# A change to a kernel

A Trainium2 kernel in raw Bass. Each change is traced through the code before it is run; then its result is given, and at the end why.

## The inputs

From the reference program:

~~~python
D_MODEL = 1024
BATCH = 1
SEQ = 256
DEPTH = 1
DEC_BATCH = 1
DEC_SEQ = 1024
PAST_LEN = 128
D_MIX = D_MODEL
POOL_WIDTH = D_MIX // 2
POOL_WINDOWS = (2, 4, 8, 16)
POOL_GROUP = POOL_WIDTH // len(POOL_WINDOWS)
MLSTM_WIDTH = D_MIX - POOL_WIDTH
MLSTM_HEADS = 4
MLSTM_HEAD_DIM = MLSTM_WIDTH // MLSTM_HEADS
CHUNK = 128
N_GATE_COLS = 4 * MLSTM_HEADS
OFF_POOL = 0
OFF_Q = OFF_POOL + POOL_WIDTH
OFF_K = OFF_Q + MLSTM_WIDTH
OFF_V = OFF_K + MLSTM_WIDTH
OFF_O = OFF_V + MLSTM_WIDTH
OFF_G = OFF_O + MLSTM_WIDTH
P_IN = OFF_G + N_GATE_COLS
N_GROUPS = 4
EXPERTS_PER_GROUP = 8
N_EXPERTS = N_GROUPS * EXPERTS_PER_GROUP
TOP_K_INNER = 2
D_EXPERT = D_MODEL // 2
MOE_BLOCK = 128
EPS = 1e-6
kernel_name = "hymba_pool_mlstm_hmoe_encoder"
_drawn_inputs = setup_inputs
def setup_inputs(seed: int = 0) -> dict:
    key = jax.random.key(seed)
    ks = jax.random.split(key, 20)
    f32 = jnp.float32
    nrm = lambda k, shape, s: jax.random.normal(k, shape, f32) * s
    H = MLSTM_HEADS
    i_bias = nrm(ks[6], (DEPTH, 2 * H), 0.1)
    f_bias = jnp.tile(jnp.linspace(3.0, 6.0, H, dtype=f32), 2)[None, :] + nrm(ks[7], (DEPTH, 2 * H), 0.1)
    return {
        "x_prompt": nrm(ks[0], (BATCH, SEQ, D_MODEL), 1.0),
        "x_sample": nrm(ks[1], (DEC_BATCH, DEC_SEQ, D_MODEL), 1.0),
        "norm1_g": 1.0 + nrm(ks[2], (DEPTH, D_MODEL), 0.05),
        "w_in": nrm(ks[3], (DEPTH, D_MODEL, P_IN), D_MODEL ** -0.5),
        "pool_w": nrm(ks[4], (DEPTH, len(POOL_WINDOWS), POOL_GROUP, POOL_GROUP), POOL_GROUP ** -0.5),
        "pool_scale": 1.0 + nrm(ks[5], (DEPTH, POOL_WIDTH), 0.1),
        "gate_b": jnp.concatenate([i_bias, f_bias], axis=-1),
        "head_norm_g": 1.0 + nrm(ks[8], (DEPTH, MLSTM_WIDTH), 0.05),
        "w_out": nrm(ks[9], (DEPTH, D_MIX, D_MODEL), D_MIX ** -0.5),
        "norm2_g": 1.0 + nrm(ks[10], (DEPTH, D_MODEL), 0.05),
        "router_group_w": nrm(ks[11], (DEPTH, D_MODEL, N_GROUPS), D_MODEL ** -0.5),
        "router_group_b": nrm(ks[12], (DEPTH, N_GROUPS), 0.01),
        "router_expert_w": nrm(ks[13], (DEPTH, D_MODEL, N_GROUPS, EXPERTS_PER_GROUP), D_MODEL ** -0.5),
        "router_expert_b": nrm(ks[14], (DEPTH, N_GROUPS, EXPERTS_PER_GROUP), 0.01),
        "expert_w_gate": nrm(ks[15], (DEPTH, N_EXPERTS, D_MODEL, D_EXPERT), D_MODEL ** -0.5),
        "expert_w_up": nrm(ks[16], (DEPTH, N_EXPERTS, D_MODEL, D_EXPERT), D_MODEL ** -0.5),
        "expert_w_down": nrm(ks[17], (DEPTH, N_EXPERTS, D_EXPERT, D_MODEL), D_EXPERT ** -0.5),
        "final_norm_g": 1.0 + nrm(ks[18], (D_MODEL,), 0.05),
    }
def setup_inputs(seed=0):
    import zlib
    import numpy as np
    out = dict(_drawn_inputs(seed))
    spreads = {}
    factors = {'router_group_b': 3.399, 'router_expert_b': 3.554}
    for name, (base, spread) in spreads.items():
        noise = np.random.default_rng([zlib.crc32(name.encode()), seed]).standard_normal(out[name].shape)
        drawn = base * np.exp(spread * noise) if base else spread * noise
        out[name] = __import__('jax').numpy.asarray(drawn.astype(out[name].dtype))
    for name, factor in factors.items():
        out[name] = (out[name] * factor).astype(out[name].dtype)
    return out
~~~

## The kernel

This version passes the check below. Parts that the changes do not touch are left out, as marked.

~~~python
from contextlib import ExitStack
import numpy as np
import concourse.bass as bass
from concourse import mybir
F32 = mybir.dt.float32
F32R = mybir.dt.float32r
BF16 = mybir.dt.bfloat16
I32 = mybir.dt.int32
ALU = mybir.AluOpType
ACT = mybir.ActivationFunctionType
AX = mybir.AxisListType
P = 128
KB = 1024
EPS = 1e-6
MASKED = -1e30
def build(nc, x_prompt, x_sample, norm1_g, w_in, pool_w, pool_scale, gate_b, head_norm_g, w_out,
# ... lines 17 to 20 left out
    T = S0 + S1
    NT = T // P
    C0 = S0 // P
    KD = D // P
    NG = pool_w.shape[1]
    WINDOWS = (2, 4, 8, 16)
    H = head_norm_g.shape[1] // P
# ... lines 28 to 30 left out
    E = GR * EPG
    F = expert_w_gate.shape[3]
    KF = F // P
    NL = GR + E
# ... lines 35 to 37 left out
    xn2_dram = nc.dram_tensor("xn2_scratch", (T, D), F32).ap()
    y_dram = nc.dram_tensor("expert_rows", (2 * T + P, D), F32).ap()
    list_dram = nc.dram_tensor("row_lists", (E * CAP, 1), I32).ap()
    pooled_dram = nc.dram_tensor("pooledT", (PW, T), F32).ap()
    ogate_dram = nc.dram_tensor("ogateT", (MW, T), F32).ap()
    def tokens(t, a, b):
        return (a[0, t * P:(t + 1) * P, :] if t < C0 else b[0, (t - C0) * P:(t - C0 + 1) * P, :])
    base = (nc.sbuf_base + 63) // 64 * 64
    top = [base]
    def at(name, off, shape, dt):
        return nc.alloc_sbuf_tensor_at(name, shape, dt, offset=off)
    def const(name, shape, dt=F32):
        size = int(np.prod(shape[1:])) * (2 if dt == BF16 else 4)
        off = top[0]
        top[0] += (size + 31) // 32 * 32
        return at(name, off, shape, dt)
    ident = const("ident", [P, P])
    identb = const("identb", [P, P], BF16)
    maskb = const("maskb", [P, 2, P], BF16)
# ... lines 57 to 63 stand in the diff
    hgain = const("hgain", [P, H])
    gbias = const("gbias", [64, 2])
    rw = const("rw", [P, KD, NL])
    rbias = const("rbias", [P, NL])
    ramp_i = const("ramp_i", [P, EPG + E], I32)
    ramp = const("ramp", [P, EPG])
    ebase = const("ebase", [P, E])
# ... lines 71 to 82 stand in the diff
    mlast = const("mlast", [64, NT])
    rgs = const("rgs", [P, NT, GR])
    rd21 = const("rd21", [P, NT])
    wts = const("wts", [P, 4, NT])
    chosen = const("chosen", [P, NT, E], BF16)
    half_steps = const("half_steps", [1, 4], I32)
    R0 = (top[0] + 63) // 64 * 64
    X0 = R0
    xT_hi = at("xT_hi", X0, [P, KD, T], F32R)
    xT_lo = at("xT_lo", X0 + 40 * KB, [P, KD, T], F32R)
    W0 = X0 + 80 * KB
    w_hi = at("w_hi", W0, [P, 4, KD, P], F32R)
    w_lo = at("w_lo", W0 + 16 * KB, [P, 4, KD, P], F32R)
    w_st = at("w_st", W0 + 32 * KB, [P, 2, KD, P], F32)
    Q0 = W0 + 40 * KB
    qT = at("qT", Q0, [P, H, T], F32)
    kT = at("kT", Q0 + 20 * KB, [P, H, T], F32)
    v = at("v", Q0 + 40 * KB, [P, NT, H, P + 1], F32)
# ... lines 101 to 107 left out
    xn = at("xn", A0 + 12 * KB, [P, 2, D], F32)
    g1_b = at("g1_b", A0 + 20 * KB, [P, D], F32)
    junk = at("junk", A0 + 24 * KB, [P, D], F32)
    g_i, g_f, g_e, g_b, g_m = (at(n, A0 + 5 * KB * i, [64, T], F32)
                               for i, n in enumerate(("g_i", "g_f", "g_e", "g_b", "g_m")))
    V0 = Q0 + 40 * KB + 4 * NT * H * (P + 1)
    ev = at("ev", V0, [P, 4, 512], F32)
    END = V0 + 8 * KB
    assert END <= nc.sbuf_usable_end, (END, nc.sbuf_usable_end, R0)
    h_fb = at("h_fb", X0, [P, 2, NT, MW], F32)
    wo_hi = at("wo_hi", X0 + 40 * KB, [P, KD, D], F32R)
    state = at("state", X0 + 72 * KB, [P, 2, H, P + 1], F32)
    dn = at("dn", X0 + 77 * KB, [P, 2, 2], F32)
    rdn = at("rdn", X0 + 77 * KB + 64, [P, 2, 2], F32)
    wo_lo = at("wo_lo", W0, [P, KD, D], F32R)
# ... lines 123 to 129 stand in the diff
        c_off[0] += (int(np.prod(shape[1:])) * 4 + 31) // 32 * 32
        return at(name, off, shape, dt)
    mixf = cbuf("mixf", [P, 2, KD, P])
    mix_hi = cbuf("mix_hi", [P, 2, KD, P], F32R)
    mix_lo = cbuf("mix_lo", [P, 2, KD, P], F32R)
    xn2T = cbuf("xn2T", [P, KD, P])
    x1 = at("x1", END - 4 * NT * D, [P, NT, D], F32)
    g2_b = at("g2_b", X0 + 72 * KB, [P, D], F32)
    og = at("og", X0 + 76 * KB, [P, 2, H, P], F32)
    xn2 = at("xn2", W0 + 32 * KB, [P, 2, D], F32)
    sq_c = at("sq_c", X0 + 36 * KB, [P, D], F32)
    assert c_off[0] <= END - 4 * NT * D
    m_off = [X0]
# ... lines 143 to 163 left out
    gf_b = at("gf_b", X0, [P, D], F32)
    f_y = at("f_y", X0 + 4 * KB, [P, NT, 2, D], F32)
    f_sq = at("f_sq", X0 + (4 + 8 * NT) * KB, [P, D], F32)
    psum = nc.alloc_psum_tensor("psum", [P, 8, 512], F32)
# ... lines 168 to 170 left out
    with ctx:
        ctx.enter_context(nc.allow_non_contiguous_dma(reason="one word to a partition"))
        def sem(name):
            return ctx.enter_context(nc.semaphore(name))
        consts_in, g1_in, list_set = sem("consts_in"), sem("g1_in"), sem("list_set")
        x_load = [sem(f"x_load{i}") for i in range(3)]
        w_load = [sem(f"w_load{i}") for i in range(2)]
        ev_out = [sem(f"ev_out{i}") for i in range(4)]
        pool_step, consts_done, bias_zero, edges_done, gate_slot_zero = (
            sem(n) for n in ("pool_step", "consts_done", "bias_zero", "edges_done", "gate_slot_zero"))
        sq_done, root_done, xn_done, xt_ready, xhi_done, xlo_done = (
            sem(n) for n in ("sq_done", "root_done", "xn_done", "xt_ready", "xhi_done", "xlo_done"))
# ... lines 183 to 193 stand in the diff
        g2_in = sem("g2_in")
        xc_in = [sem(f"xc_in{i}") for i in range(2)]
        hsum_done, hss_done, hroot_done, hrecip_done, hn_done, hT_ready, mixf_done, mixhi_done, mixlo_done = (
            sem(n) for n in ("hsum_done", "hss_done", "hroot_done", "hrecip_done", "hn_done", "hT_ready", "mixf_done",
                             "mixhi_done", "mixlo_done"))
        out_ready, x1_done, x1root_done, xn2_done, xn2T_ready, xn2T_done, logits_ready, logits_taken = (
            sem(n) for n in ("out_ready", "x1_done", "x1root_done", "xn2_done", "xn2T_ready", "xn2T_done", "logits_ready",
                             "logits_taken"))
        xn2_out = [sem(f"xn2_out{i}") for i in range(2)]
        list_out = [sem(f"list_out{i}") for i in range(2)]
        chosen_done, rank_ready, slots_done, count_ready, rounds_done, wexp_done, wts_done = (
            sem(n) for n in ("chosen_done", "rank_ready", "slots_done", "count_ready", "rounds_done", "wexp_done",
                             "wts_done"))
        e_load = [sem(f"e_load{i}") for i in range(NST)]
        row_load = [sem(f"row_load{i}") for i in range(2)]
        gx_load = [sem(f"gx_load{i}") for i in range(2)]
        ehi_done, elo_done, piece_used, row_done, rows_copied, ext_ready, exhi_done, exlo_done = (
            sem(n) for n in ("ehi_done", "elo_done", "piece_used", "row_done", "rows_copied",
                             "ext_ready", "exhi_done", "exlo_done"))
        sg_done, h_ready, ht_ready, hthi_done, htlo_done, y_left, y_right, y_out, row_step = (
            sem(n) for n in ("sg_done", "h_ready", "ht_ready", "hthi_done", "htlo_done", "y_left", "y_right", "y_out",
                             "row_step"))
        f_in = [sem(f"f_in{i}") for i in range(NT)]
        f_out, gf_in, f_sum, f_root, f_done = sem("f_out"), sem("gf_in"), sem("f_sum"), sem("f_root"), sem("f_done")
        pool_past = sem("pool_past")
        dve_step, act_step = sem("dve_step"), sem("act_step")
        block = ctx.enter_context(nc.Block())
        U, G, O, K, Q, VV = 0, NG, NG + 1, NG + 1 + H, NG + 1 + 2 * H, NG + 1 + 3 * H
        NSL = VV + H
# ... lines 223 to 229 stand in the diff
                proj += [(kind, first + c, s) for c in range(count)]
                if kind == "o" and s < 2:
                    mixer_after[len(proj) - 1] = (2 * s, 2 * s + 1)
        NPROJ = len(proj)
        last_use = {m: n + 1 for n, (_, m, _) in enumerate(proj)}
        def act_results(n):
            return sum(kind in "ukq" for kind, _, _ in proj[:n])
# ... lines 237 to 249 left out
        for n, (kind, m, s) in enumerate(proj):
# ... lines 251 to 259 left out
        NU = 4 * NT
        def unit(n):
            step, pair, d = n // 4, n // 2 % 2, n % 2
# ... lines 263 to 269 left out
        def wait(eng, s, value):
            if not isinstance(value, int) or value >= 1:
                eng.wait_ge(s, value)
# ... lines 273 to 286 left out
        def _(sp):
            def slice_in(m):
                if m >= 2:
                    sp.wait_ge(wlo_done, m - 1)
                if m == G:
                    sp.wait_ge(gate_slot_zero, 1)
                    for blk in range(4):
                        c = GATES + H * blk
                        sp.dma_start(w_st[:, m % 2, :, 32 * blk:32 * blk + H],
                                     w_in[0, :, c:c + H].rearrange("(p k) n -> p k n", k=KD)).then_inc(w_load[m % 2], 16)
# ... lines 297 to 311 left out
            ):
                sp.dma_start(dst, src).then_inc(consts_in, 16)
            sp.wait_ge(bias_zero, 1)
            for d in range(2):
                for kind in range(2):
                    c = kind * 2 * H + d * H
                    sp.dma_start(gbias[32 * d:32 * d + H, kind:kind + 1],
                                 gate_b[0:1, c:c + H].rearrange("a h -> h a")).then_inc(consts_in, 16)
# ... lines 320 to 330 left out
            sp.wait_ge(h_done, NU)
            sp.wait_ge(state_done, NU)
            sp.dma_start(g2_b[:, :], norm2_g[0:1, :].broadcast_to([P, D])).then_inc(g2_in, 16)
# ... lines 334 to 341 left out
            def piece_in(piece, src, d2):
                number, slot, _, _ = piece
                wait(sp, elo_done, number - NST + 1)
                dst = e_st[:, slot, :, :]
                sp.dma_start(dst if d2 else dst.rearrange("p a n -> p (a n)"), src).then_inc(e_load[slot], 16)
# ... lines 347 to 371 left out
            last = 2 * n_half - 1
# ... lines 373 to 375 left out
            sp.dma_start(gf_b[:, :], final_norm_g.rearrange("(a d) -> a d", a=1).broadcast_to([P, D])).then_inc(gf_in, 16)
            for t in range(NT):
                for k in range(2):
                    sp.dma_start(f_y[:, t, k, :], y_dram[k * T + t * P:k * T + (t + 1) * P, :]).then_inc(f_in[t], 16)
# ... lines 380 to 384 left out
        def _(pool):
# ... lines 386 to 389 left out
            for t in range(3):
                x_in_tile(t)
                if t == 0:
                    pool.dma_start(g1_b[:, :], norm1_g[0:1, :].broadcast_to([P, D])).then_inc(g1_in, 16)
            pool.memset(gbias[:, :], 0.0).then_inc(bias_zero, 1)
            pool.memset(ident[:, :], 0.0).then_inc(pool_step, 1)
            pool.memset(epsc[:, :], EPS).then_inc(consts_done, 1)
            pool.memset(onec[:, :], 1.0).then_inc(consts_done, 1)
            pool.wait_ge(pool_step, 1)
            pool.affine_select(out=ident[:, :], in_=ident[:, :], compare_op=ALU.not_equal, fill=1.0, base=0,
                               pattern=[[-1, P]], channel_multiplier=1).then_inc(consts_done, 1)
            for t in range(3, NT):
# ... lines 402 to 411 stand in the diff
                pool.affine_select(out=maskb[:, d, :], in_=maskb[:, d, :], compare_op=ALU.is_ge, fill=MASKED, base=0,
# ... lines 413 to 422 stand in the diff
                for j in range(w // 2 - 1):
                    pool.memset(edge[:, g, 15 - j:16 - j], w / (j + 1 + w // 2)).then_inc(edges_done, 1)
            pool.iota(rowval[:, :, :], pattern=[[T, 2], [P, NT]], base=0, channel_multiplier=1).then_inc(consts_done, 1)
            pool.iota(sentinel[:, :], pattern=[[0, E * CAP // 80 // P], [1, P]], base=2 * T,
# ... lines 427 to 433 stand in the diff
            for i, (kind, c, s) in enumerate(ring):
                a, n = SEGS[s]
                dram = ogate_dram if kind == "o" else pooled_dram
                pool.wait_ge(ev_full, i + 1)
                pool.dma_start(dram[c * P:(c + 1) * P, a:a + n], ev[:, i % 4, 0:n]).then_inc(ev_out[i % 4], 16)
            pool.wait_ge(list_set, 16)
            for t in order:
                pool.wait_ge(h_done, complete_after(t))
                pool.tensor_tensor(h_fb[:, 0, t, :], h_fb[:, 0, t, :], h_fb[:, 1, t, :], ALU.add).then_inc(hsum_done, 1)
# ... lines 443 to 448 left out
            for i, t in enumerate(order):
# ... lines 450 to 458 left out
            def list_in(i, b):
                wait(pool, rows_copied, i - 1)
                wait(pool, ext_ready, i - 1)
# ... lines 462 to 494 left out
        @block.tensor
        def _(pe):
            def product3(out, a, b, start, stop):
                (a_hi, a_lo), (b_hi, b_lo) = a, b
# ... lines 499 to 504 stand in the diff
                    pe.wait_ge(xlo_done, t - 1)
                for k in range(KD):
                    last = pe.transpose(psum[:, 4 + 2 * (t % 2) + k // 4, (k % 4) * P:(k % 4 + 1) * P],
                                        xn[:, t % 2, k:D:KD], ident[:, :])
                last.then_inc(xt_ready, 1)
            pe.wait_ge(consts_done, 3)
            for t in range(4):
                x_transposes(t)
            def mix_pooled(g):
                pe.wait_ge(pooled, g + 1)
                for s in range(len(SEGS)):
# ... lines 516 to 521 left out
                    for col, seq, m in parts:
                        first = pos[seq] + a + col - (S0 if seq else 0)
                        last = pe.matmul(out[:, col:col + m], wpool[:, g, :], u_ext[:, g, first:first + m],
                                         start=True, stop=True)
                    last.then_inc(mixer_ready, 1)
            pe.wait_ge(consts_in, 16 * 11)
            for n, (kind, m, s) in enumerate(proj):
# ... lines 529 to 532 left out
                for k in range(KD):
                    last = product3(psum[:, n % 4, 0:length], (w_hi[:, m % 4, k, :], w_lo[:, m % 4, k, :]),
                                    (xT_hi[:, k, a:a + length], xT_lo[:, k, a:a + length]), k == 0, k == KD - 1)
                last.then_inc(proj_ready, 1)
                if n < NT - 4:
                    x_transposes(4 + n)
                for g in mixer_after.get(n, ()):
                    mix_pooled(g)
                if kind == "o" and n + 1 < NPROJ and proj[n + 1][0] == "k":
# ... lines 542 to 554 stand in the diff
                n = NPROJ + t
                if t == 0:
                    pe.wait_ge(wlo_done, NSL)
                bank_free(pe, n)
                for k in range(KD):
                    tok = slice(t * P, (t + 1) * P)
                    last = product3(psum[:, n % 4, :], (xT_hi[:, k, tok], xT_lo[:, k, tok]),
                                    (w_hi[:, :, k, :], w_lo[:, :, k, :]), k == 0, k == KD - 1)
                last.then_inc(proj_ready, 1)
            def unit_scores(n):
                step, pair, d, ck = unit(n)
# ... lines 566 to 573 stand in the diff
                    last = pe.matmul(psum[:, 4 * d, (2 + hh_) * P:(3 + hh_) * P], kT[:, h, tok], qT[:, h, tok],
                                     start=True, stop=True)
                last.then_inc(kq_ready, 1)
# ... lines 577 to 603 stand in the diff
            pe.wait_ge(v_ones, 1)
            pe.wait_ge(state_zero, 1)
            pe.wait_ge(cols_done, 1)
            unit_scores(0)
            for n in range(NU):
                if n + 1 < NU:
                    unit_scores(n + 1)
                unit_rows(n)
            def h_transposes(i):
# ... lines 613 to 615 left out
                for k in range(H):
                    last = pe.transpose(psum[:, 4, k * P:(k + 1) * P], h_fb[:, 0, order[i], k * P:(k + 1) * P],
                                        ident[:, :])
                last.then_inc(hT_ready, 1)
            def out_rows(t, half):
                if half == 0:
# ... lines 622 to 624 left out
                for k in range(KD):
                    c = slice(half * 512, (half + 1) * 512)
                    last = product3(psum[:, 2 * (t % 2) + half, :], (mix_hi[:, t % 2, k, :], mix_lo[:, t % 2, k, :]),
                                    (wo_hi[:, k, c], wo_lo[:, k, c]), k == 0, k == KD - 1)
                if half == 1:
                    last.then_inc(out_ready, 1)
            def xn2_transposes(t):
# ... lines 632 to 634 left out
                for k in range(KD):
                    last = pe.transpose(psum[:, 5 + k // 4, (k % 4) * P:(k % 4 + 1) * P], xn2[:, t % 2, k:D:KD],
                                        ident[:, :])
                last.then_inc(xn2T_ready, 1)
            def router(t, ranks_read):
# ... lines 640 to 644 left out
                for k in range(KD):
                    last = pe.matmul(psum[:, 7, 0:NL], xn2T[:, k, :], rw[:, k, :], start=(k == 0), stop=(k == KD - 1))
                last.then_inc(logits_ready, 1)
            def ranks(t):
                pe.wait_ge(chosen_done, t + 1)
                for t2 in range(t):
                    pe.matmul(psum[:, 7, 64:64 + E], onesb[:, :], chosen[:, t2, :], start=(t2 == 0), stop=False)
# ... lines 652 to 658 stand in the diff
            for t in range(NT + 3):
                if 0 <= t - 3 < NT and t != NT + 1:
                    ranks(t - 3)
                if t < NT:
                    out_rows(t, 0)
# ... lines 664 to 675 left out
            for t in range(NT):
                last = pe.matmul(psum[:, 7, 128:128 + E], onesb[:, :], chosen[:, t, :], start=(t == 0), stop=(t == NT - 1))
            last.then_inc(count_ready, 1)
            def ex_transposes(i, b):
                pe.wait_ge(gx_load[b], slot_loads(i, b))
                wait(pe, exlo_done, i)
                for k in range(KD):
                    last = pe.transpose(psum[:, 2 + k // 4, (k % 4) * P:(k % 4 + 1) * P], gx[:, b, k:D:KD], ident[:, :])
                last.then_inc(ext_ready, 1)
            def gate_up(i, b):
                pe.wait_ge(exlo_done, i + 1)
                wait(pe, h_ready, i)
                for c in range(8):
                    number, _, r, _ = gu_piece(i, c)
                    pe.wait_ge(elo_done, number + 1)
                    for kk in range(2):
                        k = 2 * (c // 2) + kk
                        last = product3(psum[:, c % 2, :], (ex_hi[:, b, k, :], ex_lo[:, b, k, :]),
                                        (e_hi[:, r, kk, :], e_lo[:, r, kk, :]), k == 0, k == KD - 1)
                    last.then_inc(piece_used, 1)
            def down(piece, i):
                pe.wait_ge(htlo_done, i + 1)
                wait(pe, y_left, i)
                wait(pe, y_right, i)
                for c in range(4):
                    number, _, r, _ = piece(c)
                    pe.wait_ge(elo_done, number + 1)
                    for half in range(2):
                        last = product3(psum[:, 4 + half, :], (ht_hi[:, c, :], ht_lo[:, c, :]),
                                        (e_hi[:, r, half, :], e_lo[:, r, half, :]), c == 0, c == 3)
                    last.then_inc(piece_used, 1)
            def h_turn(i):
                pe.wait_ge(h_ready, i + 1)
                for k in range(KF):
                    last = pe.transpose(psum[:, 6, k * P:(k + 1) * P], hh[:, k:F:KF], ident[:, :])
                last.then_inc(ht_ready, 1)
# ... lines 712 to 728 left out
        def _(act):
            steps = [0]
            def link(ins):
                steps[0] += 1
                ins.then_inc(act_step, 1)
                act.wait_ge(act_step, steps[0])
            def w_part(m):
# ... lines 736 to 738 left out
                act.activation(w_hi[:, m % 4, :, :], w_st[:, m % 2, :, :], ACT.Copy).then_inc(whi_done, 1)
# ... lines 740 to 749 left out
            def take(n):
                kind, m, s = proj[n]
                a, length = SEGS[s]
                src = psum[:, n % 4, 0:length]
                if kind != "g":
                    act.wait_ge(proj_ready, n + 1)
                if kind == "u":
                    act.wait_ge(pads_zero, 1)
                    parts = [(0, pos[0], S0), (S0, pos[1], length - S0)] if s == 0 else [(0, pos[1] + a - S0, length)]
                    for col, first, w in parts:
                        ins = act.activation(u_ext[:, m, first:first + w], src[:, col:col + w], ACT.Copy)
                    ins.then_inc(act_took, 1)
                elif kind == "o":
                    i = place["o", m - O, s]
                    ring_slot(i)
                    act.activation(ev[:, i % 4, 0:length], src, ACT.Sigmoid).then_inc(ev_full, 1)
# ... lines 766 to 771 stand in the diff
                if s == len(SEGS) - 1 and m + 4 < NSL:
                    w_part(m + 4)
                if kind == "o" and m == O + 1 and s == 0:
                    act.wait_ge(g_abs, 1)
                    act.activation(g_e[:, :], g_e[:, :], ACT.Exp).then_inc(g_exp, 1)
                    act.wait_ge(g_exp, 1)
                    act.activation(g_e[:, :], g_e[:, :], ACT.Ln, bias=onec[0:64, :], scale=1.0).then_inc(g_ln, 1)
                for g in mixer_after.get(n, ()):
                    for s2 in range(len(SEGS)):
# ... lines 781 to 783 left out
                        act.activation(ev[:, i % 4, 0:SEGS[s2][1]], psum[:, 4 + (3 * g + s2) % 4, 0:SEGS[s2][1]],
                                       ACT.Copy, scale=pscale[:, g:g + 1]).then_inc(ev_full, 1)
            act.wait_ge(consts_done, 2)
            for t in range(NT):
# ... lines 788 to 791 left out
                act.activation(stat[:, 1, t:t + 1], stat[:, 0, t:t + 1], ACT.Sqrt, bias=epsc[:, :],
                               scale=1.0 / D).then_inc(root_done, 1)
# ... lines 794 to 799 left out
            take(1)
            x_part(NT - 1)
            for n in range(2, NPROJ):
                take(n)
            act.wait_ge(turned, 1)
# ... lines 805 to 816 stand in the diff
                act.wait_ge(proj_ready, NPROJ + t + 1)
                src = psum[:, (NPROJ + t) % 4, :].rearrange("p (h n) -> p h n", h=H)
                if t == 0:
                    act.wait_ge(v_ones, 1)
                act.activation(v[:, t, 0:H - 1, 0:P], src[:, 1:H, :], ACT.Copy)
                act.activation(v[:, t, H - 1, 0:P], src[:, 0, :], ACT.Copy).then_inc(v_took, 1)
            for i in range(4):
                act.wait_ge(ev_out[i], 16 * len(ring[i::4]))
            act.wait_ge(cols_done, 1)
            def head_squares(i):
                t = order[i]
                act.wait_ge(hsum_done, i + 1)
                for h in range(H):
# ... lines 830 to 833 left out
            for n in range(NU):
                step, pair, d, ck = unit(n)
                while squared < NT and complete_after(order[squared]) + 5 <= n:
                    head_squares(squared)
                    squared += 1
                act.wait_ge(kq_ready, n + 1)
                if n >= 2:
                    act.wait_ge(kv_ready, n - 1)
# ... lines 842 to 848 stand in the diff
                    act.wait_ge(s_done, n - 1)
                for hh_ in range(2):
                    r = d * H + 2 * pair + hh_
                    ins = act.activation(wgt[:, d, hh_, :], psum[:, 4 * d + 1, hh_ * P:(hh_ + 1) * P], ACT.Exp,
                                         bias=cols[:, ck, 0, r:r + 1])
                ins.then_inc(wgt_done, 1)
                if n % 4 == 3 and step < KD:
                    i = step
                    act.wait_ge(wo_load[i % 2], 16 * (i // 2 + 1))
                    act.activation(wo_hi[:, i, :], w_st[:, i % 2, :, :].rearrange("p k n -> p (k n)"),
                                   ACT.Copy).then_inc(wohi_done, 1)
            def head_roots(first, stop):
                act.wait_ge(hss_done, stop)
                act.activation(hstat[:, 1, first:stop, :], hstat[:, 0, first:stop, :], ACT.Sqrt, bias=epsc[:, :],
                               scale=1.0 / P).then_inc(hroot_done, 1)
            def norm_heads(i):
# ... lines 865 to 867 left out
                for h in range(H):
                    ins = act.activation(h_fb[:, 0, t, h * P:(h + 1) * P], h_fb[:, 0, t, h * P:(h + 1) * P], ACT.Copy,
                                         scale=hstat[:, 1, i, h:h + 1])
                ins.then_inc(hn_done, 1)
            def mix_hi_part(i):
# ... lines 873 to 875 left out
                act.activation(mix_hi[:, i % 2, :, :], mixf[:, i % 2, :, :], ACT.Copy).then_inc(mixhi_done, 1)
            def second_root(i):
# ... lines 878 to 881 left out
                act.activation(stat[:, 3, i:i + 1], stat[:, 2, i:i + 1], ACT.Sqrt, bias=epsc[:, :],
                               scale=1.0 / D).then_inc(x1root_done, 1)
# ... lines 884 to 898 left out
            act.wait_ge(h_done, NU)
# ... lines 900 to 912 left out
            act.activation(rd21[:, :], rd21[:, :], ACT.Exp).then_inc(wexp_done, 1)
            def hi_part(piece):
                number, slot, r, loads = piece
                act.wait_ge(e_load[slot], 16 * loads)
                wait(act, piece_used, number - NRG + 1)
                act.activation(e_hi[:, r, :, :], e_st[:, slot, :, :], ACT.Copy).then_inc(ehi_done, 1)
# ... lines 919 to 924 left out
            def ht_hi_part(i):
                act.wait_ge(ht_ready, i + 1)
                act.activation(ht_hi[:, :, :], psum[:, 6, :].rearrange("p (k n) -> p k n", k=KF),
                               ACT.Copy).then_inc(hthi_done, 1)
            def y_half(i, b, whole):
                act.wait_ge(piece_used, whole)
                act.activation(yo[:, b, 0:512], psum[:, 4, :], ACT.Copy).then_inc(y_left, 1)
            def silu(i):
                act.wait_ge(piece_used, gu_piece(i, 7)[0] + 1)
                wait(act, h_ready, i)
# ... lines 935 to 969 left out
            for t in range(NT):
# ... lines 971 to 974 left out
                act.activation(wts[:, 3, t:t + 1], wts[:, 2, t:t + 1], ACT.Sqrt, bias=epsc[:, :],
                               scale=1.0 / D).then_inc(f_root, 1)
        @block.vector
        def _(dve):
            steps = [0]
            def link(ins):
                steps[0] += 1
                ins.then_inc(dve_step, 1)
                dve.wait_ge(dve_step, steps[0])
# ... lines 984 to 1015 left out
            def pool_group(g):
# ... lines 1017 to 1019 left out
                src, bufs, r = u_ext[:, g, :], (ps_a, ps_b), 1
# ... lines 1021 to 1055 left out
            def gates_in(s, n):
# ... lines 1057 to 1061 left out
                dve.tensor_scalar(g_f[:, a:a + length], psum[64:P, n % 4, 0:length], gbias[:, 1:2], None,
                                  ALU.add).then_inc(gates_took, 1)
            def gate_rows():
                dve.wait_ge(g_ln, 1)
# ... lines 1066 to 1089 left out
                link(dve.scalar_tensor_tensor(out=g_b[:, :], in0=g_f[:, :], scalar=-1.0, in1=g_m[:, :],
                                              op0=ALU.mult, op1=ALU.subtract))
                link(dve.tensor_tensor(chunked(g_f), chunked(g_e), per_chunk(mlast), ALU.subtract))
                link(turn(g_m, g_e))
                link(turn(g_e, g_i))
                link(turn(g_i, g_b))
                turn(g_b, g_f)
                dve.tensor_tensor(mlast[:, :], mprev[:, :], mlast[:, :], ALU.subtract).then_inc(rows_ready, 1)
            for n, (kind, m, s) in enumerate(proj):
                if kind == "g":
# ... lines 1100 to 1102 left out
                if kind == "g" and s == len(SEGS) - 1:
                    dve.wait_ge(gates_took, 3)
                    dve.scalar_tensor_tensor(out=g_e[:, :], in0=g_f[:, :], scalar=-1.0, in1=g_f[:, :],
                                             op0=ALU.mult, op1=ALU.min).then_inc(g_abs, 1)
                    dve.wait_ge(edges_done, N_EDGE)
                    pool_group(0)
                    pool_group(1)
# ... lines 1110 to 1116 stand in the diff
            def pair_of(x):
# ... lines 1118 to 1152 stand in the diff
                if n < NU:
                    weighted(n)
                if n >= 1:
                    heads_out(n - 1)
                if n % 4 == 0 and 1 <= n // 4 <= KD:
# ... lines 1158 to 1161 left out
            def mix(i):
# ... lines 1163 to 1165 left out
                for k in range(H):
                    ins = dve.scalar_tensor_tensor(out=mixf[:, b, NG + k, :], in0=psum[:, 4, k * P:(k + 1) * P],
                                                   scalar=hgain[:, k:k + 1], in1=og[:, b, k, :],
                                                   op0=ALU.mult, op1=ALU.mult)
# ... lines 1170 to 1175 left out
            def residual(i):
# ... lines 1177 to 1180 left out
                dve.tensor_tensor(x1_t, x1_t, two(2 * b), ALU.add).then_inc(x1_done, 1)
            def second_norm(i):
# ... lines 1183 to 1190 left out
                dve.scalar_tensor_tensor(out=xn2[:, b, :], in0=x1[:, t, :], scalar=stat[:, 3, i:i + 1],
                                         in1=g2_b[:, :], op0=ALU.mult, op1=ALU.mult).then_inc(xn2_done, 1)
# ... lines 1193 to 1204 left out
            def route(t):
                dve.wait_ge(logits_ready, t + 1)
                wait(dve, chosen_done, t)
                dve.tensor_tensor(rt[:, 16:16 + NL], psum[:, 7, 0:NL], rbias[:, :], ALU.add).then_inc(logits_taken, 1)
# ... lines 1209 to 1226 left out
                dve.tensor_tensor(chosen[:, t, :], both[:, 0:E], both[:, E:2 * E], ALU.add).then_inc(chosen_done, 1)
            def list_rows(t):
                dve.wait_ge(rank_ready, t + 1)
                wait(dve, slots_done, t)
# ... lines 1231 to 1235 left out
            def head_reciprocal(part, first, stop):
                dve.wait_ge(hroot_done, part)
                dve.reciprocal(hstat[:, 1, first:stop, :], hstat[:, 1, first:stop, :]).then_inc(hrecip_done, 1)
            dve.wait_ge(consts_done, N_CONST)
# ... lines 1240 to 1382 left out
~~~

## The check

Each version is built for the chip and then run in the instruction-level simulator with its race detector on. The run must end, and the outputs must be finite and agree with the reference within bounds. A version can fail by a data race, a semaphore race, a deadlock, NaN or inf, wrong values, a read of memory that it has not written, or a refusal by the build. The simulator fills memory that was never written with NaN and refuses most reads of bytes that still belong to an earlier tile.

## Change 1, to the kernel above

~~~diff
--- before.py
+++ after.py
@@ -57,7 +57,6 @@
     laterb = const("laterb", [P, P], BF16)
     onesb = const("onesb", [P, P], BF16)
     zero_row = const("zero_row", [64, P])
-    sel = const("sel", [64, 8, P])
     edge = const("edge", [P, NG, 16])
     wpool = const("wpool", [P, NG, P])
     pscale = const("pscale", [P, NG])
@@ -71,12 +70,13 @@
     rowval = const("rowval", [P, 2, NT], I32)
     epsc = const("epsc", [P, 1])
     onec = const("onec", [P, 1])
-    cols = const("cols", [P, NT, 4, 8])
+    cols = const("cols", [P, NT, 3, 8])
     decay = const("decay", [P, 8, NT])
     stat = const("stat", [P, 4, NT])
     hstat = const("hstat", [P, 2, NT, H])
     slot_i = const("slot_i", [P, NT, 2], I32)
-    negm = const("negm", [64, T])
+    tok_rows = const("tok_rows", [P, T])
+    negm, e_inter = tok_rows[0:64], tok_rows[64:P]
     rt = at("rt", top[0] - 4 * T, [P, 512], F32)
     sentinel = at("sentinel", top[0] - 4 * T, [80, E * CAP // 80], I32)
     mprev = const("mprev", [64, NT])
@@ -123,7 +123,7 @@
     uk = at("uk", V0, [P, 2, 2, P], F32)
     wgt = at("wgt", V0 + 2 * KB, [P, 2, 2, P], F32)
     sT = at("sT", V0 + 4 * KB, [P, 2, 2, P], F32)
-    tq = at("tq", X0 + 77 * KB + 128, [P, 2, 2, P + 1], F32)
+    qi = at("qi", X0 + 77 * KB + 128, [P, 2, 2, P], F32)
     c_off = [Q0]
     def cbuf(name, shape, dt=F32):
         off = c_off[0]
@@ -183,11 +183,11 @@
         pads_zero, whi_done, wlo_done, proj_ready, act_took, gates_took, v_took = (
             sem(n) for n in ("pads_zero", "whi_done", "wlo_done", "proj_ready", "act_took", "gates_took", "v_took"))
         pooled, mixer_ready, ev_full = sem("pooled"), sem("mixer_ready"), sem("ev_full")
-        g_abs, g_exp, g_ln, rows_ready, turned, dec_ready, cols_done, v_ones, state_zero = (
+        g_abs, g_exp, g_ln, rows_ready, turned, dec_ready, cols_done, v_ones, state_zero, e_inter_done = (
             sem(n) for n in ("g_abs", "g_exp", "g_ln", "rows_ready", "turned", "dec_ready", "cols_done", "v_ones",
-                             "state_zero"))
-        kq_ready, nm_ready, uk_done, wgt_done, s_done, kv_ready, num_done, state_done, h_done = (
-            sem(n) for n in ("kq_ready", "nm_ready", "uk_done", "wgt_done", "s_done", "kv_ready", "num_done", "state_done", "h_done"))
+                             "state_zero", "e_inter_done"))
+        kq_ready, nm_ready, uk_done, wgt_done, s_done, qi_done, kv_ready, rdn_done, state_done, h_done = (
+            sem(n) for n in ("kq_ready", "nm_ready", "uk_done", "wgt_done", "s_done", "qi_done", "kv_ready", "rdn_done", "state_done", "h_done"))
         wo_load = [sem(f"wo_load{i}") for i in range(2)]
         wohi_done, wolo_done = sem("wohi_done"), sem("wolo_done")
         c_in = [sem(f"c_in{i}") for i in range(2)]
@@ -223,7 +223,7 @@
         COL = {U: 0, Q: PW, K: PW + MW, VV: PW + 2 * MW, O: PW + 3 * MW}
         GATES = PW + 4 * MW
         N_EDGE = sum(w - 1 for w in WINDOWS)
-        N_CONST = 20
+        N_CONST = 12
         proj, mixer_after = [], {}
         for first, count, kind in ((U, NG, "u"), (G, 1, "g"), (O, H, "o"), (K, H, "k"), (Q, H, "q")):
             for s in range(len(SEGS)):
@@ -402,10 +402,10 @@
                 x_in_tile(t)
             pool.memset(zero_row[:, :], 0.0).then_inc(consts_done, 1)
             pool.memset(onesb[:, :], 1.0).then_inc(consts_done, 1)
-            for tile, value in ((identb[:, :], 0.0), (maskb[:, :, :], 0.0), (laterb[:, :], 1.0), (sel[:, :, :], 0.0),
+            for tile, value in ((identb[:, :], 0.0), (maskb[:, :, :], 0.0), (laterb[:, :], 1.0),
                                 (edge[:, :, :], 1.0)):
                 pool.memset(tile, value).then_inc(pool_step, 1)
-            pool.wait_ge(pool_step, 6)
+            pool.wait_ge(pool_step, 5)
             pool.affine_select(out=identb[:, :], in_=identb[:, :], compare_op=ALU.not_equal, fill=1.0, base=0,
                                pattern=[[-1, P]], channel_multiplier=1).then_inc(consts_done, 1)
             for d, sign in enumerate((1, -1)):
@@ -413,10 +413,6 @@
                                    pattern=[[sign, P]], channel_multiplier=-sign).then_inc(consts_done, 1)
             pool.affine_select(out=laterb[:, :], in_=laterb[:, :], compare_op=ALU.is_ge, fill=0.0, base=-1,
                                pattern=[[1, P]], channel_multiplier=-1).then_inc(consts_done, 1)
-            for r in range(2 * H):
-                pool.affine_select(out=sel[:, r, :], in_=sel[:, r, :], compare_op=ALU.not_equal, fill=1.0,
-                                   base=-(32 * (r // H) + r % H), pattern=[[0, P]],
-                                   channel_multiplier=1).then_inc(consts_done, 1)
             for g, w in enumerate(WINDOWS):
                 for j in range(w // 2):
                     pool.memset(edge[:, g, j:j + 1], w / (j + w // 2)).then_inc(edges_done, 1)
@@ -427,7 +423,7 @@
                       channel_multiplier=0).then_inc(pool_step, 1)
             pool.iota(ramp_i[:, 0:EPG], pattern=[[-1, EPG]], base=EPG, channel_multiplier=0).then_inc(pool_step, 1)
             pool.iota(ramp_i[:, EPG:EPG + E], pattern=[[CAP, E]], base=0, channel_multiplier=0).then_inc(pool_step, 1)
-            pool.wait_ge(pool_step, 9)
+            pool.wait_ge(pool_step, 8)
             pool.tensor_copy(ramp[:, :], ramp_i[:, 0:EPG]).then_inc(consts_done, 1)
             pool.tensor_copy(ebase[:, :], ramp_i[:, EPG:EPG + E]).then_inc(consts_done, 1)
             pool.dma_start(list_dram.rearrange("(q n) a -> q (n a)", q=80), sentinel[:, :]).then_inc(list_set, 16)
@@ -499,6 +495,8 @@
                 pe.matmul(out, a_hi, b_hi, start=start, stop=False)
                 pe.matmul(out, a_hi, b_lo, start=False, stop=False)
                 return pe.matmul(out, a_lo, b_hi, start=False, stop=stop)
+            def picks(row):
+                return ident[:, row:row + 1].broadcast_to([P, P])
             def x_transposes(t):
                 pe.wait_ge(xn_done, t + 1)
                 if t >= 2:
@@ -542,13 +540,13 @@
                     pe.wait_ge(ev_full, place["a", NG - 1, 2] + 1)
                     pe.wait_ge(rows_ready, 1)
                     for c in range(NT):
-                        for kind4, row in enumerate((g_m, g_e, g_i, g_b)):
-                            o = (c % 3) * 144 + kind4 * 36
+                        for kind, row in enumerate((g_m, g_i, g_b)):
+                            o = (c % 3) * 108 + kind * 36
                             last = pe.transpose(psum[:, 4 + c // 3, o:o + 36], row[0:36, c * P:(c + 1) * P],
                                                 ident[0:36, 0:36])
                     last.then_inc(turned, 1)
                     for r in range(2 * H):
-                        last = pe.matmul(psum[:, 7, 256 + r * NT:256 + (r + 1) * NT], sel[:, r, :], mlast[:, :],
+                        last = pe.matmul(psum[:, 7, 256 + r * NT:256 + (r + 1) * NT], picks(32 * (r // H) + r % H)[0:64], mlast[:, :],
                                          start=True, stop=True)
                     last.then_inc(dec_ready, 1)
             for t in range(NT):
@@ -566,8 +564,7 @@
                 tok = slice(ck * P, (ck + 1) * P)
                 heads = (2 * pair, 2 * pair + 1)
                 if n >= 2:
-                    pe.wait_ge(state_done, n - 1)
-                    pe.wait_ge(wgt_done, n - 1)
+                    pe.wait_ge(qi_done, n - 1)
                 for hh_, h in enumerate(heads):
                     pe.transpose(psum[:, 4 * d, hh_ * P:(hh_ + 1) * P], kT[:, h, tok], ident[:, :])
                 for hh_, h in enumerate(heads):
@@ -577,27 +574,25 @@
                 for hh_, h in enumerate(heads):
                     out = psum[:, 4 * d + 1, hh_ * P:(hh_ + 1) * P]
                     pe.matmul(out, identb[:, :], maskb[:, d, :], start=True, stop=False)
-                    last = pe.matmul(out, sel[:, d * H + h, :], negm[:, tok], start=False, stop=True)
+                    pe.matmul(out, picks(32 * d + h), tok_rows[:, tok], start=False, stop=True)
+                for hh_, h in enumerate(heads):
+                    last = pe.matmul(psum[:, 4 * d + 1, (2 + hh_) * P:(3 + hh_) * P],
+                                     picks(64 + 32 * d + h), tok_rows[:, tok], start=True, stop=True)
                 last.then_inc(nm_ready, 1)
             def unit_rows(n):
                 step, pair, d, ck = unit(n)
-                tok = slice(ck * P, (ck + 1) * P)
                 heads = (2 * pair, 2 * pair + 1)
+                pe.wait_ge(qi_done, n + 1)
                 if n >= 2:
-                    pe.wait_ge(num_done, n - 1)
-                if n >= 4:
-                    pe.wait_ge(state_done, n - 3)
+                    pe.wait_ge(h_done, n - 1)
+                    pe.wait_ge(state_done, n - 1)
                 for hh_, h in enumerate(heads):
-                    pe.matmul(psum[:, 4 * d + 3, hh_ * (P + 1):(hh_ + 1) * (P + 1)], qT[:, h, tok],
-                              state[:, d, h, :], start=True, stop=True)
-                pe.wait_ge(s_done, n + 1)
-                pe.wait_ge(uk_done, n + 1)
-                for hh_, h in enumerate(heads):
-                    last = pe.matmul(psum[:, 4 * d + 2, hh_ * (P + 1):(hh_ + 1) * (P + 1)], sT[:, d, hh_, :],
-                                     v[:, ck, h, :], start=True, stop=True)
+                    out = psum[:, 4 * d + 2, hh_ * (P + 1):(hh_ + 1) * (P + 1)]
+                    pe.matmul(out, qi[:, d, hh_, :], state[:, d, h, :], start=True, stop=False)
+                    last = pe.matmul(out, sT[:, d, hh_, :], v[:, ck, h, :], start=False, stop=True)
                 if carries(step):
                     for hh_, h in enumerate(heads):
-                        last = pe.matmul(psum[:, 4 * d, hh_ * (P + 1):(hh_ + 1) * (P + 1)], uk[:, d, hh_, :],
+                        last = pe.matmul(psum[:, 4 * d + 3, hh_ * (P + 1):(hh_ + 1) * (P + 1)], uk[:, d, hh_, :],
                                          v[:, ck, h, :], start=True, stop=True)
                 last.then_inc(kv_ready, 1)
             pe.wait_ge(v_took, NT)
@@ -652,7 +647,7 @@
                 pe.matmul(psum[:, 7, 64:64 + E], laterb[:, :], chosen[:, t, :], start=(t == 0),
                           stop=True).then_inc(rank_ready, 1)
             pe.wait_ge(wolo_done, KD)
-            pe.wait_ge(num_done, NU)
+            pe.wait_ge(h_done, NU)
             pe.wait_ge(consts_done, N_CONST)
             h_transposes(0)
             h_transposes(1)
@@ -766,6 +761,8 @@
                 elif kind == "k":
                     if m == K and s == 0:
                         act.wait_ge(dec_ready, 1)
+                        act.activation(e_inter, g_e[:, :], ACT.Exp).then_inc(e_inter_done, 1)
+                        act.wait_ge(e_inter_done, 1)
                     act.activation(kT[:, m - K, a:a + length], src, ACT.Copy, scale=float(P) ** -0.5).then_inc(act_took, 1)
                 elif kind == "q":
                     act.activation(qT[:, m - Q, a:a + length], src, ACT.Copy).then_inc(act_took, 1)
@@ -805,12 +802,12 @@
             act.wait_ge(dec_ready, 1)
             for b in range(4):
                 cs = min(3, NT - 3 * b)
-                for kind4 in range(4):
+                for kind in range(3):
                     for d in range(2):
-                        src = psum[:, 4 + b, 0:cs * 144].rearrange("p (c r) -> p c r", c=cs)
-                        o = kind4 * 36 + 32 * d
-                        act.activation(cols[:, 3 * b:3 * b + cs, kind4, d * H:(d + 1) * H], src[:, :, o:o + H],
-                                       ACT.Exp if kind4 else ACT.Copy)
+                        src = psum[:, 4 + b, 0:cs * 108].rearrange("p (c r) -> p c r", c=cs)
+                        o = kind * 36 + 32 * d
+                        act.activation(cols[:, 3 * b:3 * b + cs, kind, d * H:(d + 1) * H], src[:, :, o:o + H],
+                                       ACT.Exp if kind else ACT.Copy)
             act.activation(decay[:, :, :], psum[:, 7, 256:256 + 2 * H * NT].rearrange("p (r c) -> p r c", r=2 * H),
                            ACT.Exp).then_inc(cols_done, 1)
             for t in range(NT):
@@ -842,7 +839,7 @@
                 for hh_ in range(2):
                     r = d * H + 2 * pair + hh_
                     ins = act.activation(uk[:, d, hh_, :], psum[:, 4 * d, hh_ * P:(hh_ + 1) * P], ACT.Copy,
-                                         scale=cols[:, ck, 3, r:r + 1])
+                                         scale=cols[:, ck, 2, r:r + 1])
                 ins.then_inc(uk_done, 1)
                 act.wait_ge(nm_ready, n + 1)
                 if n >= 2:
@@ -1110,7 +1107,7 @@
                     gate_rows()
                     pool_group(2)
                     pool_group(3)
-            dve.wait_ge(dec_ready, 1)
+            dve.wait_ge(e_inter_done, 1)
             dve.memset(v[:, :, :, P:P + 1], 1.0).then_inc(v_ones, 1)
             dve.wait_ge(proj_ready, NPROJ + NT)
             dve.memset(state[:, :, :, :], 0.0).then_inc(state_zero, 1)
@@ -1118,35 +1115,37 @@
                 return x[:, 0:2 * (P + 1)].rearrange("p (h n) -> p h n", h=2)
             def weighted(n):
                 step, pair, d, ck = unit(n)
+                tok = slice(ck * P, (ck + 1) * P)
                 dve.wait_ge(wgt_done, n + 1)
                 if n >= 2:
                     dve.wait_ge(kv_ready, n - 1)
                 dve.tensor_tensor(sT[:, d, :, :], psum[:, 4 * d, 2 * P:4 * P].rearrange("p (h n) -> p h n", h=2),
                                   wgt[:, d, :, :], ALU.mult).then_inc(s_done, 1)
+                dve.tensor_tensor(qi[:, d, :, :], qT[:, 2 * pair:2 * pair + 2, tok],
+                                  psum[:, 4 * d + 1, 2 * P:4 * P].rearrange("p (h n) -> p h n", h=2),
+                                  ALU.mult).then_inc(qi_done, 1)
             def heads_out(n):
                 step, pair, d, ck = unit(n)
                 r = d * H + 2 * pair
                 dve.wait_ge(kv_ready, n + 1)
+                num = pair_of(psum[:, 4 * d + 2, :])
+                wait(dve, h_done, n - 1)
+                link(dve.tensor_tensor(dn[:, d, :], num[:, :, P], cols[:, ck, 1, r:r + 2], ALU.max))
+                link(dve.scalar_tensor_tensor(out=dn[:, d, :], in0=num[:, :, P], scalar=-1.0,
+                                              in1=dn[:, d, :], op0=ALU.mult, op1=ALU.max))
+                dve.reciprocal(rdn[:, d, :], dn[:, d, :]).then_inc(rdn_done, 1)
                 if carries(step):
                     for hh_ in range(2):
                         ins = dve.scalar_tensor_tensor(
                             out=state[:, d, 2 * pair + hh_, :], in0=state[:, d, 2 * pair + hh_, :],
                             scalar=decay[:, r + hh_, step:step + 1],
-                            in1=psum[:, 4 * d, hh_ * (P + 1):(hh_ + 1) * (P + 1)], op0=ALU.mult, op1=ALU.add)
+                            in1=psum[:, 4 * d + 3, hh_ * (P + 1):(hh_ + 1) * (P + 1)], op0=ALU.mult, op1=ALU.add)
                 else:
                     ins = dve.memset(state[:, d, 2 * pair:2 * pair + 2, :], 0.0)
                 ins.then_inc(state_done, 1)
-                wait(dve, h_done, n - 1)
-                link(dve.tensor_tensor(tq[:, d, :, :], pair_of(psum[:, 4 * d + 3, :]),
-                                       cols[:, ck, 1, r:r + 2].unsqueeze(2).broadcast_to([P, 2, P + 1]), ALU.mult))
-                dve.tensor_tensor(tq[:, d, :, :], tq[:, d, :, :], pair_of(psum[:, 4 * d + 2, :]), ALU.add).then_inc(num_done, 1)
-                dve.wait_ge(num_done, n + 1)
-                link(dve.tensor_tensor(dn[:, d, :], tq[:, d, :, P], cols[:, ck, 2, r:r + 2], ALU.max))
-                link(dve.scalar_tensor_tensor(out=dn[:, d, :], in0=tq[:, d, :, P], scalar=-1.0,
-                                              in1=dn[:, d, :], op0=ALU.mult, op1=ALU.max))
-                link(dve.reciprocal(rdn[:, d, :], dn[:, d, :]))
+                dve.wait_ge(rdn_done, n + 1)
                 dve.tensor_tensor(h_fb[:, d, ck, 2 * pair * P:(2 * pair + 2) * P].rearrange("p (h n) -> p h n", h=2),
-                                  tq[:, d, :, 0:P], rdn[:, d, :].unsqueeze(2).broadcast_to([P, 2, P]),
+                                  num[:, :, 0:P], rdn[:, d, :].unsqueeze(2).broadcast_to([P, 2, P]),
                                   ALU.mult).then_inc(h_done, 1)
             dve.wait_ge(cols_done, 1)
             for n in range(NU + 1):
~~~

### Trace

1. Hunks in order.
- `sel` is removed; `cols` becomes [P, NT, 3, 8]; `tok_rows` [P, T] holds `negm` (partitions 0:64) and `e_inter` (64:128).
- `tq` is replaced by `qi` [P, 2, 2, P] at the same offset, 2 KiB.
- New semaphores `e_inter_done`, `qi_done`, `rdn_done`; `num_done` goes; `N_CONST` 20 to 12.
- Pool: the `sel` memset and eight selects go; `pool_step` waits 6 to 5 and 9 to 8.
- PE: `picks(row)`; three gate transposes at stride 108; the decay matmul uses `picks(...)[0:64]`.
- `unit_scores`: waits `qi_done`; reads `tok_rows`; new matmuls into bank 4d+1, columns 256:512.
- `unit_rows`: numerator accumulates in bank 4d+2; kv moves to bank 4d+3; new waits.
- The PE wait on `num_done` becomes `h_done`.
- ACT: `Exp` of `g_e` into `e_inter`; `cols` indices shift.
- DVE: `v` memset waits `e_inter_done`; `qi` product; `heads_out` reads PSUM directly.

2. Counters. Eight `consts_done` increments go, 20 − 8 = 12. `pool_step`: ident 1, four memsets give 5, three iotas give 8. Both waits match. PE earlier has `pe.wait_ge(consts_done, 3)`, met by epsc, onec and the `ident` select, which orders `picks` after `ident` is written.

3. Space. `sel` frees 4096 bytes, `cols` frees 320; `tok_rows` takes 4·T = 5120 per partition like `negm`. `rt` and `sentinel` still sit at `top[0] - 4 * T`. `qi` is 2048 bytes against 2064 for `tq`, ending at X0 + 79 KiB + 128, below W0. Nothing grows.

4. Writing `e_inter`: are its bytes free? `sentinel` covers partitions 0:80 of the same bytes, so it overlaps `e_inter` on 64:80. The reader is `pool.dma_start(list_dram..., sentinel[:, :]).then_inc(list_set, 16)`, and the only printed wait on `list_set` is Pool's, after the ring loop. The ACT write follows `act.wait_ge(dec_ready, 1)`, which follows `rows_ready`, which follows `gate_rows`. `negm` overlaps `sentinel` on 0:64 and is written in `gate_rows`; the lines that order that write after the DMA (1066 to 1089) are left out. Any wait placed ahead of the `negm` write reaches ACT through `rows_ready`, PE and `dec_ready`. No printed line shows the race; the point stays open.

5. Is `g_e` still alive? `g_e` lies in the A0 region, whose definition is left out. The same place held `act.wait_ge(dec_ready, 1)` ahead of the first `kT` write, and DVE waited `dec_ready` ahead of the `v` memset, so both overwrites were held behind the gate readers. The new reader is covered on both sides: `act.wait_ge(e_inter_done, 1)` precedes the `kT` write, and `dve.wait_ge(e_inter_done, 1)` precedes the memset. In `gate_rows`, `link(turn(g_m, g_e))` then `link(turn(g_e, g_i))` leave in `g_e` the row that old kind 1 transposed and exponentiated, so the value agrees. Input starts at partition 0, output at 64, 64 partitions each; `gates_in` makes the mirror move on DVE. For ScalarE the Trainium skill does not say.

6. Are all 128 partitions of `tok_rows` written and finite? The matmul now contracts over 128 rows, and 0 × inf would give NaN. `negm` was already contracted over its 64 rows. `e_inter` is written on all 64 rows from `g_e[:, :]`. Padding rows come from zeroed weights (`gate_slot_zero`) and zero `gbias`, so they follow the same formulas with gates near zero; the exponent is stabilised against m, and old rows 0:36 passed through the same transposes. PE reaches the read after `pe.wait_ge(cols_done, 1)`, which ACT increments after its own wait on `e_inter_done`. Written and ordered.

7. `picks`. lhsT[k, m] = ident[k, row], so out[m, n] = rhs[row, n], as `sel` gave. Rows: 0..3 and 32..35 for `negm`, 64..67 and 96..99 for `e_inter`. With `[0:64]`, K = 64 matches `mlast`. The free step of 0 on a stationary fp32 operand is new; on this the Trainium skill does not say, so a refusal is a residual risk only.

8. Bank 4d+1 written-bits. PSUM — Partial Sum Buffer in the Trainium skill states that a first matmul clears bits over the bank, not data. Each group closes before the next `start=True`: mask+negm for hh 0, then hh 1, then two single matmuls. Bank 4d+2: qi·state plus sT·v for hh 0 in columns 0:129, then hh 1 in 129:258. No group interleaves.

9. `unit_scores(n)` overwrites banks 4d and 4d+1 after `qi_done >= n-1`, that is unit n−2, same d. For n = 2 the value is 1, for 39 it is 38. DVE ran `weighted(0)` after `wgt_done >= 1`. Vector Engine (VectorE: DVE Perf Modes) warns that same-engine read-after-write is unsafe; here the `sT` and `qi` products are independent reads, and the queue is strict FIFO per PSUM — Partial Sum Buffer. The `sT` read of bank 4d carries its increment on `s_done`, not `qi_done`; the kernel relies on the later same-engine increment elsewhere too (`turn(g_b, g_f)` before `rows_ready`). ACT's `uk` reads precede the `wgt` ops likewise.

10. Bank conflict ACT against DVE. ACT reads bank 4d+1 for unit n, DVE after `wgt_done >= n+1`. ACT for n+2 needs `nm_ready >= n+3`, behind `qi_done >= n+1`. Bank 4d: ACT n+2 needs `kq_ready`, behind the same wait. Serialised.

11. `unit_rows(n)`: `qi_done >= n+1` covers `qi`, `sT`, and `uk` through `wgt_done`. Bank 4d+2 is last read by the `h_done` op of n−2, bank 4d+3 by the `state_done` op of n−2; both waited at n−1. State of the pair was updated at n−4, covered. DVE rewrites `qi[:, d]` at n after `kv_ready >= n-1`. State update waits `kv_ready >= n+1`. `qi` bytes alias `xT_lo`, last read before `proj_ready` NPROJ+NT, which DVE waits.

12. Deadlock? PE: scores 0, 1, rows 0, scores 2 (needs qi 1), rows 1 (qi 2), scores 3, rows 2 (h_done 1, state_done 1). DVE: weighted 0, weighted 1, heads_out 0, weighted 2 (kv 1). Every need is issued earlier. Last trip: rows 39 needs qi 40, h_done 38; `h_done` reaches 40.

13. `heads_out`. `dn` writes are linked; `rdn_done >= n+1` precedes the final read; `wait(dve, h_done, n - 1)` guards `rdn`, and the earlier reciprocal's read of `dn`. Each op has at most one PSUM input. Values: qi[k, t] = qT[k, t]·e[t], so num = e·(q·state) + sT·v, denominator column included. Old kinds 2, 3 become 1, 2; NT = 10 gives c = 9 in bank 7, offsets up to 108, clear of 256.

14. Weighing. No printed line yields a certain fault. Open risks, in order: the stride-0 `picks` operand at build, the `sentinel` overlap on partitions 64:80, same-engine coverage by `qi_done`. The riskiest new access is the `e_inter` write, held by `act.wait_ge(dec_ready, 1)` and closed by `e_inter_done`. A pass is forecast.

Verdict before the run: it passes the check (chance of passing: 62 in 100).

### Result

The version passed the check.

## Why change 1 passed

A near version failed with a data race:

~~~text
RaceCondition: Serialization hazard (Pool instruction with Q7 core 4 reading SBUF partitions 64-79 then Pool instruction with Q7 core 0 reading SBUF partitions 64-79): the earlier instruction is Pool instruction #32 and engine Pool is only synchronized with Pool instructions through #28 when the current instruction issues; two Q7 cores both reading, or both writing, the same 16 SBUF partitions at the same time can corrupt data and hang the Pool engine (seen on trn2 hardware). Make the Pool engine wait for the earlier instruction's completion before it issues the current one.
Earlier instruction:
[cut]
~~~

From that version to this one (the hunks that bear on the fault; 2 others are left out):

~~~diff
--- before.py
+++ after.py
@@ -58,5 +58,4 @@
     onesb = const("onesb", [P, P], BF16)
     zero_row = const("zero_row", [64, P])
-    sel = const("sel", [P, 8, P])
     edge = const("edge", [P, NG, 16])
     wpool = const("wpool", [P, NG, P])
@@ -225,5 +224,5 @@
         GATES = PW + 4 * MW
         N_EDGE = sum(w - 1 for w in WINDOWS)
-        N_CONST = 28
+        N_CONST = 12
         proj, mixer_after = [], {}
         for first, count, kind in ((U, NG, "u"), (G, 1, "g"), (O, H, "o"), (K, H, "k"), (Q, H, "q")):
@@ -404,8 +403,8 @@
             pool.memset(zero_row[:, :], 0.0).then_inc(consts_done, 1)
             pool.memset(onesb[:, :], 1.0).then_inc(consts_done, 1)
-            for tile, value in ((identb[:, :], 0.0), (maskb[:, :, :], 0.0), (laterb[:, :], 1.0), (sel[:, :, :], 0.0),
+            for tile, value in ((identb[:, :], 0.0), (maskb[:, :, :], 0.0), (laterb[:, :], 1.0),
                                 (edge[:, :, :], 1.0)):
                 pool.memset(tile, value).then_inc(pool_step, 1)
-            pool.wait_ge(pool_step, 6)
+            pool.wait_ge(pool_step, 5)
             pool.affine_select(out=identb[:, :], in_=identb[:, :], compare_op=ALU.not_equal, fill=1.0, base=0,
                                pattern=[[-1, P]], channel_multiplier=1).then_inc(consts_done, 1)
@@ -415,9 +414,4 @@
             pool.affine_select(out=laterb[:, :], in_=laterb[:, :], compare_op=ALU.is_ge, fill=0.0, base=-1,
                                pattern=[[1, P]], channel_multiplier=-1).then_inc(consts_done, 1)
-            for r in range(2 * H):
-                for half in (sel[0:64, r, :], sel[64:P, r, :]):
-                    pool.affine_select(out=half, in_=half, compare_op=ALU.not_equal, fill=1.0,
-                                       base=-(32 * (r // H) + r % H), pattern=[[0, P]],
-                                       channel_multiplier=1).then_inc(consts_done, 1)
             for g, w in enumerate(WINDOWS):
                 for j in range(w // 2):
@@ -502,4 +496,6 @@
                 pe.matmul(out, a_hi, b_lo, start=False, stop=False)
                 return pe.matmul(out, a_lo, b_hi, start=False, stop=stop)
+            def picks(row):
+                return ident[:, row:row + 1].broadcast_to([P, P])
             def x_transposes(t):
                 pe.wait_ge(xn_done, t + 1)
@@ -579,8 +575,8 @@
                     out = psum[:, 4 * d + 1, hh_ * P:(hh_ + 1) * P]
                     pe.matmul(out, identb[:, :], maskb[:, d, :], start=True, stop=False)
-                    pe.matmul(out, sel[0:64, d * H + h, :], negm[:, tok], start=False, stop=True)
+                    pe.matmul(out, picks(32 * d + h), tok_rows[:, tok], start=False, stop=True)
                 for hh_, h in enumerate(heads):
-                    last = pe.matmul(psum[:, 4 * d + 1, (2 + hh_) * P:(3 + hh_) * P], sel[64:P, d * H + h, :],
-                                     e_inter[:, tok], start=True, stop=True)
+                    last = pe.matmul(psum[:, 4 * d + 1, (2 + hh_) * P:(3 + hh_) * P],
+                                     picks(64 + 32 * d + h), tok_rows[:, tok], start=True, stop=True)
                 last.then_inc(nm_ready, 1)
             def unit_rows(n):
~~~

The weakest place was the selector for the rows at partitions 64:128. The near version widened `sel` to `[P, 8, P]` and filled it on Pool with `for half in (sel[0:64, r, :], sel[64:P, r, :])`, one `affine_select` after another with no wait between them.

In a Pool compute instruction the Q7 cores are counted from the operand's start partition, so partitions 64-79 belong to core 0 in the `sel[64:P]` selects. They belong to core 4 in an instruction that starts at partition 0 and spans them. The message names this pair: core 4 in instruction #32, then core 0, with Pool synchronized only through #28. It does not name #32, but #32 reads these partitions and comes after the last `pool_step` wait, so it is one of the full-height `affine_select` instructions on `identb`, `maskb` or `laterb`; counting four on from #28 points to `laterb`. The rule comes from the message: two cores must not both read, or both write, the same 16 partitions at the same time. The hazard is real on trn2. The old `sel` had 64 partitions from start 0, so it kept the common core map.

This version removes the block. `picks(row)` returns `ident[:, row:row + 1].broadcast_to([P, P])`, which PE reads after `pe.wait_ge(consts_done, 3)`. With `picks(64 + 32 * d + h)` over all of `tok_rows`, no selector at partition 64 has to be built. The counts follow: `N_CONST` 28 − 16 = 12, and the `pool_step` waits become 5 and 8.

The trace in hindsight. Steps 2 and 7 decided it: the counts (20 − 8 = 12, `pool_step` 5 and 8) and `picks` returning the rows `sel` returned. Steps 9 to 12 closed the new PSUM bank waits. The trace did not consider the Pool core hazard, since the change removes those selects.

Steps 4 and 5 rested on left-out lines (the wait before the `negm` write, the A0 layout), and step 6 guessed at finite padding rows. The pass settles these doubts for the build and the simulator: the stride-0 `picks` operand, the `sentinel` overlap on 64:80, ACT writing at partition 64 from partition 0, and `qi_done` covering the earlier `sT` read. On the chip: not run.

To carry over. When a change adds Pool compute instructions whose operand starts at a partition other than 0, list which Q7 core serves each 16 partitions in the neighbouring Pool instructions, and look for a completion wait wherever the core differs. When a Pool block is removed instead, recount every wait on the semaphores it incremented.
